# A change to a kernel

A Trainium2 kernel in raw Bass. Each change is traced through the code before it is run; then its result is given, and at the end why.

## The inputs

From the reference program:

~~~python
D_MODEL = 1024
BATCH = 1
SEQ = 256
DEPTH = 1
HEAD_DIM = 64
MIX_WIDTH = D_MODEL
A_HEADS = (MIX_WIDTH // 2) // HEAD_DIM
A_KV_HEADS = 2
B_HEADS = (MIX_WIDTH - A_HEADS * HEAD_DIM) // HEAD_DIM
B_KV_HEADS = 2
A_W = A_HEADS * HEAD_DIM
A_KV_W = A_KV_HEADS * HEAD_DIM
B_W = B_HEADS * HEAD_DIM
B_KV_W = B_KV_HEADS * HEAD_DIM
IN_WIDTH = A_W + 2 * A_KV_W + B_W + 2 * B_KV_W
Q_BLOCK = 128
WINDOW = 128
GRID_W = 64
ROPE_THETA = 10000.0
REL_BUCKETS = 32
REL_MAX_DIST = 128
N_GROUPS = 4
EXPERTS_PER_GROUP = 8
TOP_K = 2
D_EXPERT = D_MODEL // 2
EPS = 1e-6
NEG_INF = -1e30
kernel_name = "hymba_axial_window_hmoe_encoder"
_drawn_inputs = setup_inputs
def setup_inputs(seed: int = 0) -> dict:
    key = jax.random.key(seed)
    ks = jax.random.split(key, 20)
    L, D, F = DEPTH, D_MODEL, D_EXPERT
    G, E = N_GROUPS, EXPERTS_PER_GROUP
    nrm = lambda k, shape, scale: jax.random.normal(k, shape, jnp.float32) * scale
    return {
        "x": nrm(ks[0], (BATCH, SEQ, D), 1.0),
        "norm1_g": 1.0 + nrm(ks[1], (L, D), 0.02),
        "w_in": nrm(ks[2], (L, D, IN_WIDTH), D ** -0.5),
        "qn_g": 1.0 + nrm(ks[3], (L, HEAD_DIM), 0.02),
        "kn_g": 1.0 + nrm(ks[4], (L, HEAD_DIM), 0.02),
        "sink": nrm(ks[5], (L, B_HEADS), 0.5),
        "rel_bias": nrm(ks[6], (REL_BUCKETS, B_HEADS), 0.5),
        "gnorm_a": 1.0 + nrm(ks[7], (L, A_W), 0.02),
        "gnorm_b": 1.0 + nrm(ks[8], (L, B_W), 0.02),
        "w_o": nrm(ks[9], (L, MIX_WIDTH, D), MIX_WIDTH ** -0.5),
        "norm2_g": 1.0 + nrm(ks[10], (L, D), 0.02),
        "w_group": nrm(ks[11], (L, D, G), D ** -0.5),
        "b_group": nrm(ks[12], (L, G), 0.01),
        "w_expert": nrm(ks[13], (L, D, G * E), D ** -0.5),
        "b_expert": nrm(ks[14], (L, G * E), 0.01),
        "w_gate": nrm(ks[15], (L, G, E, D, F), D ** -0.5),
        "w_up": nrm(ks[16], (L, G, E, D, F), D ** -0.5),
        "w_down": nrm(ks[17], (L, G, E, F, D), F ** -0.5),
        "final_g": 1.0 + nrm(ks[18], (D,), 0.02),
    }
def setup_inputs(seed=0):
    import zlib
    import numpy as np
    out = dict(_drawn_inputs(seed))
    spreads = {}
    factors = {'kn_g': 4.1,
     'sink': 8.0,
     'gnorm_a': 9.588,
     'gnorm_b': 10.763,
     'b_group': 26.473,
     'b_expert': 34.55,
     'final_g': 8.332,
     'norm2_g': 4.556}
    for name, (base, spread) in spreads.items():
        noise = np.random.default_rng([zlib.crc32(name.encode()), seed]).standard_normal(out[name].shape)
        drawn = base * np.exp(spread * noise) if base else spread * noise
        out[name] = __import__('jax').numpy.asarray(drawn.astype(out[name].dtype))
    for name, factor in factors.items():
        out[name] = (out[name] * factor).astype(out[name].dtype)
    return out
~~~

## The kernel

This version passes the check below. Parts that the changes do not touch are left out, as marked.

~~~python
from contextlib import ExitStack
import numpy as np
import concourse.bass as bass
from concourse import mybir
F32 = mybir.dt.float32
I32 = mybir.dt.int32
BF16 = mybir.dt.bfloat16
ALU = mybir.AluOpType
ACT = mybir.ActivationFunctionType
AX_X = mybir.AxisListType.X
P = 128
D = 1024
S = 256
TT = S // P
HD = 64
KC = D // P
IN_W = 1536
WINDOW = 128
BUCKETS = 32
GRID_W = 64
GROUPS, PER_GROUP = 4, 8
EXPERTS = GROUPS * PER_GROUP
F = D // 2
FC = F // P
EPS = 1e-6
NEG = -1e30
CAP = 64
HALF_CAP = CAP // 2
SLOT = 4096
RING = 11
PIECES = FC
LAST_PIECES = ((0, 1), (2,), (3,))
FIXED = 4
WAYS = (2, 2, 4, 4, 2, 2, 4, 4, 4, 4)
UNITS = len(WAYS)
WIDE = 2 * WAYS.count(2)
assert sum(WAYS) == EXPERTS
C_ID, C_UP, C_ONE, C_IOTA = 0, 128, 256, 384
C_ORD = C_IOTA + CAP
C_TIE = C_ORD + 8
C_TIE_COL = C_TIE + EXPERTS
C_E_COL = C_TIE_COL + 1
C_ALL = C_E_COL + 1
def shape_constants():
# ... lines 45 to 52 left out
    col = np.tile(np.arange(GRID_W), S // GRID_W).astype(np.float32)[:, None] * inv
    ang = np.concatenate([row, row, col, col], -1).reshape(TT, P, HD).transpose(1, 0, 2)
    sign = np.tile(np.repeat(np.array([-1.0, 1.0], np.float32), half // 2), 2)
# ... lines 56 to 70 left out
def bcast(ap, axis, n):
    v = ap.unsqueeze(axis)
    shape = list(v.shape)
    shape[axis] = n
    return v.broadcast_to(shape)
def fill_slot(f):
    return f % RING
def fill_count(f):
    return f // RING + 1
def ways(u):
    return WAYS[u]
def first_place(u):
    return sum(WAYS[v] for v in range(u) if WAYS[v] == WAYS[u]) + (WIDE if WAYS[u] == 4 else 0)
def fill_at(u, m, a):
    return 3 * sum(WAYS[:u]) + ways(u) * m + a
FILLED_BY = {fill_at(u, m, a): (u, m) for u in range(UNITS) for m in range(3) for a in range(ways(u))}
def build_encoder(nc, x, x_cols, gain_cols, norm1_g, w_in, qn_g, kn_g, sink, rel_bias, gnorm_a, gnorm_b, w_o, norm2_g,
                  w_group, b_group, w_expert, b_expert, w_gate, w_up, w_down, final_g, consts, rope, onehot, out):
    bias_line = nc.dram_tensor("bias_line", [8, 4 * P], F32, kind="Internal").ap()
# ... lines 90 to 96 left out
    with ExitStack() as ctx:
        def sb(name, cols, dt=F32, parts=P):
            return ctx.enter_context(nc.sbuf_tensor(name, [parts, cols], dt))
        def sem(name):
            return ctx.enter_context(nc.semaphore(name))
# ... lines 102 to 187 left out
        HALVES = [(t, slice(512 * half, 512 * half + 512)) for t in range(TT) for half in range(2)]
        at = [0]
        def scratch(n):
            at[0] += n
            return region_q[:, at[0] - n:at[0]]
# ... lines 193 to 208 left out
        ps = [ctx.enter_context(nc.psum_tensor(f"bank{b}", [P, 512], F32)) for b in range(8)]
# ... lines 210 to 230 left out
        pick_ready, pick_w_ready, gathered, picks_turned, xg_act, xg_dve = map(
            sem, ("pick_ready", "pick_w_ready", "gathered", "picks_turned", "xg_act", "xg_dve"))
        gate_done, up_done, silu_done, act_done, act_turned, hT_ready = map(sem, ("gate_done", "up_done", "silu_done", "act_done", "act_turned", "hT_ready"))
        down_done, y_ready, y_second, place_ready, scattered, sc_free = map(
            sem, ("down_done", "y_ready", "y_second", "place_ready", "scattered", "sc_free"))
        ov_turned, ov_nT, ov_free, ov_in, ov_gu, ov_silu, ov_act, ov_act_turned, ov_hT, ov_y, ov_added = map(
            sem, ("ov_turned", "ov_nT", "ov_free", "ov_in", "ov_gu", "ov_silu", "ov_act", "ov_act_turned", "ov_hT", "ov_y", "ov_added"))
# ... lines 238 to 241 left out
        KV, QB, QA = range(3)
        STEPS = [(g, jg, qt) for g in (1, 0) for qt in range(TT) for jg in range(2)]
        block = ctx.enter_context(nc.Block())
        @block.sync
        def _(sp):
# ... lines 247 to 258 left out
            def load(u, m, a, expert):
                f = fill_at(u, m, a)
                s = fill_slot(f)
                src = (gate_e, up_e, down_e)[m]
                sp.dma_start(slots[s], src[bass.ds(expert, 1)].rearrange("a p n -> (a p) n")).then_inc(slot_in[s], 16)
            def wait_used(f):
                u, m = FILLED_BY[f - RING]
                sp.wait_ge((gate_done, up_done, down_done)[m], (u + 1) * (2 if m == 2 else 1))
# ... lines 267 to 285 left out
            def order_of(u):
                e0 = first_place(u)
                return [sp.value_load(expert_at[0:1, e0 + a:e0 + a + 1], min_val=0, max_val=EXPERTS - 1) for a in range(ways(u))]
# ... lines 289 to 301 left out
            def load_piece(u, m, a, k, pieces):
                f = fill_at(u, m, a)
                s = fill_slot(f)
                cols = slice(k * SLOT // pieces, (k + 1) * SLOT // pieces)
                src = (gate_e, up_e, down_e)[m]
                sp.dma_start(slots[s][:, cols], src[bass.ds(experts[a], 1), :, cols].rearrange("a p n -> (a p) n")).then_inc(
                    slot_in[s] if k == pieces - 1 else first_pieces_in, 16)
# ... lines 309 to 315 left out
            for k in range(FC):
# ... lines 317 to 321 left out
                load_piece(2, 1, 0, k, FC)
            for u in range(2, UNITS):
                if u > 2:
                    experts = order_of(u)
                for m in range(3 if u < UNITS - 1 else 2):
                    for a in range(ways(u)):
                        if fill_at(u, m, a) > fill_at(2, 1, 0):
                            wait_used(fill_at(u, m, a))
                            load(u, m, a, experts[a])
            for a in range(4):
                wait_used(fill_at(UNITS - 1, 2, a))
            for k, rows in enumerate(LAST_PIECES):
                cols = slice(rows[0] * D, (rows[-1] + 1) * D)
                for a in range(4):
                    sp.dma_start(slots[fill_slot(fill_at(UNITS - 1, 2, a))][:, cols],
                                 down_e[bass.ds(experts[a], 1), :, cols].rearrange("a p d -> (a p) d")).then_inc(last_in[k], 16)
            sp.wait_ge(flag_ready, 1)
            over = sp.value_load(over_flag[0:1, 0:1], min_val=0, max_val=1)
            with sp.If(over > 0):
                sp.wait_ge(down_done, 2 * UNITS)
                with sp.Fori(0, EXPERTS) as e:
                    sp.wait_ge(ov_free, e + 1)
# ... lines 344 to 354 left out
            def link(ins):
                n[0] += 1
                ins.then_inc(pool_chain, 1)
                pool.wait_ge(pool_chain, n[0])
            def rstd(dst, src, width, cols, ready):
                link(pool.tensor_scalar(dst, src, 1.0 / width, EPS, ALU.mult, ALU.add))
                pool.tensor_tensor(dst, dst, neg_half[:, 0:cols], ALU.pow).then_inc(ready, 1)
# ... lines 362 to 424 left out
        def _(act):
# ... lines 426 to 482 left out
            def cut_probs(s):
                act.wait_ge(probs_turned, 2 * s + 2)
                if s >= 2:
                    act.wait_ge(weighted_v, s - 1)
                act.activation(probsT[:, s % 2, 1], ps[5][:].rearrange("p (l q) -> p l q", l=4), ACT.Copy).then_inc(probsT_act, 1)
            def square_o(g, t, k):
                act.wait_ge(o_ready, k)
                w = o_sb[:, t, 512 * g:512 * g + 512]
                if (g, t) != (1, 0):
                    act.wait_ge(sso_ready, 2 * (1 - g) + t)
                act.activation(o_junk, w, ACT.Square, accum_out=sso[:, g, t:t + 1]).then_inc(sso_ready, 1)
# ... lines 494 to 534 left out
            def gathered_out(i):
                act.wait_ge(gathered, 2 * i + 1)
                act.activation(xgT[:, 0:4, :], ps[GD0][:].rearrange("p (c s) -> p c s", c=4), ACT.Copy).then_inc(xg_act, 1)
            def silu(i):
                act.wait_ge(gate_done, i + 1)
                if i > 0:
                    act.wait_ge(act_done, i)
                act.activation(silu_sb, ps[GATE][:], ACT.Silu).then_inc(silu_done, 1)
            def down_out(i):
                act.wait_ge(scattered, 4 * i + 4)
                for half in range(2):
                    act.wait_ge(down_done, 2 * i + 1 + half)
                    act.activation(y_slots[:, 512 * half:512 * half + 512], ps[GD0 + half][:], ACT.Copy).then_inc(y_ready, 1)
            gathered_out(0)
            act.wait_ge(ranks_turned, 1)
            act.activation(ranks_T[0:EXPERTS, :], ps[SC0][0:EXPERTS, :], ACT.Copy).then_inc(ranks_cut, 1)
            silu(0)
            for i in range(1, UNITS):
                gathered_out(i)
                down_out(i - 1)
                silu(i)
            act.wait_ge(scattered, 4 * UNITS)
            act.wait_ge(down_done, 2 * UNITS - 1)
            act.activation(y_slots[:, 0:512], ps[GD0][:], ACT.Copy).then_inc(y_ready, 1)
            act.wait_ge(flag_ready, 1)
            over = act.value_load(over_flag[0:1, 0:1], min_val=0, max_val=1)
# ... lines 561 to 566 left out
            for k, (t, cols) in enumerate(HALVES):
                act.wait_ge(sc_free, 4 * (UNITS - 1) + k + 3)
                act.activation(final_out[:, t, cols], h[:, t, cols], ACT.Square, accum_out=ssf[:, k:k + 1]).then_inc(ssf_ready, 1)
        @block.vector
        def _(dve):
            n = [0]
            def link(ins):
                n[0] += 1
                ins.then_inc(dve_chain, 1)
                dve.wait_ge(dve_chain, n[0])
# ... lines 577 to 611 left out
            def cut_probs(s):
                dve.wait_ge(probs_turned, 2 * s + 1)
                if s >= 2:
                    dve.wait_ge(weighted_v, s - 1)
                dve.tensor_copy(probsT[:, s % 2, 0], ps[4][:].rearrange("p (l q) -> p l q", l=4)).then_inc(probsT_dve, 1)
# ... lines 617 to 631 left out
            def mix_out(g, t, k, bank=7):
                dve.wait_ge(mix_turned, k)
                dve.tensor_tensor(mixT[:, 1 - g, t], ps[bank][:].rearrange("p (c t) -> p c t", c=4),
                                  bcast(gT[:, 8 + 4 * g:12 + 4 * g], 2, P), ALU.mult).then_inc(mixT_ready, 1)
            def add_projection(g, t, half, k, bank):
                dve.wait_ge(projected, k)
                if g == 0:
                    dve.wait_ge(h_added, 4)
                part = h[:, t, 512 * half:512 * half + 512]
                dve.scalar_tensor_tensor(part, ps[bank][:], ro[:, g, t:t + 1], part, ALU.mult, ALU.add).then_inc(h_added, 1)
            def turn_out(k, t):
                dve.wait_ge(qk_turned, k)
                dve.tensor_copy(qkT[:, 0:4, t * P:(t + 1) * P], ps[7][:].rearrange("p (b t) -> p b t", b=4)).then_inc(qkT_ready, 1)
# ... lines 645 to 706 left out
            dve.tensor_copy(hTr[:, 4:8, P:2 * P], ps[7][:].rearrange("p (c t) -> p c t", c=4)).then_inc(hTr_dve, 1)
            dve.wait_ge(rstd2_ready, 2)
            dve.wait_ge(routed, 1)
            def mark(ins):
                n[0] += 1
                ins.then_inc(dve_chain, 1)
                return n[0]
            def after(k):
                dve.wait_ge(dve_chain, k)
            for t in range(TT):
                k = mark(dve.scalar_tensor_tensor(logits[:, t, :], ps[2][:, 36 * t:36 * t + 36], rstd2[:, t:t + 1], router_b[:],
                                                  ALU.mult, ALU.add))
            gl = logits[:, :, 0:GROUPS]
            el = logits[:, :, GROUPS:GROUPS + EXPERTS].rearrange("p t (g e) -> p t g e", g=GROUPS)
            orders = bcast(bcast(order8, 1, GROUPS), 1, TT)
            after(k)
            k_max = mark(dve.tensor_reduce(m1, el, AX_X, ALU.max))
            k_g = mark(dve.tensor_reduce(gmax, gl, AX_X, ALU.max))
            after(k_max)
            k_tied = mark(dve.tensor_tensor(tied, el, bcast(m1, 3, PER_GROUP), ALU.is_equal))
            after(k_g)
            dve.tensor_tensor(g_off, gl, bcast(gmax, 2, GROUPS), ALU.subtract).then_inc(gexp_asked, 1)
            after(k_tied)
            k_tied = mark(dve.tensor_tensor(tied, tied, orders, ALU.mult))
            dve.wait_ge(gexp_asked, 1)
            k_g = mark(dve.scalar_tensor_tensor(g_hot, g_off, 0.0, bcast(order8[:, 0:GROUPS], 1, TT), ALU.is_equal, ALU.mult))
            after(k_tied)
            k_top = mark(dve.tensor_reduce(top, tied, AX_X, ALU.max))
            after(k_g)
            k_g = mark(dve.tensor_reduce(g_top, g_hot, AX_X, ALU.max))
            after(k_top)
            k_hot = mark(dve.tensor_tensor(hot1, tied, bcast(top, 3, PER_GROUP), ALU.is_equal))
            after(k_g)
            k_g = mark(dve.tensor_tensor(g_hot, g_hot, bcast(g_top, 2, GROUPS), ALU.is_equal))
            after(k_hot)
            k_rest = mark(dve.scalar_tensor_tensor(rest, hot1, NEG, el, ALU.mult, ALU.add))
            after(k_rest)
            k_max = mark(dve.tensor_reduce(m2, rest, AX_X, ALU.max))
            after(k_max)
            k_tied = mark(dve.tensor_tensor(tied, rest, bcast(m2, 3, PER_GROUP), ALU.is_equal))
            dve.tensor_tensor(e2, m2, m1, ALU.subtract).then_inc(e2_asked, 1)
            after(k_tied)
            k_tied = mark(dve.tensor_tensor(tied, tied, orders, ALU.mult))
            after(k_tied)
            k_top = mark(dve.tensor_reduce(top, tied, AX_X, ALU.max))
            after(k_top)
            k_hot = mark(dve.tensor_tensor(hot2, tied, bcast(top, 3, PER_GROUP), ALU.is_equal))
            after(k_hot)
            k_both = mark(dve.tensor_tensor(tied, hot1, hot2, ALU.add))
            after(k_both)
            dve.tensor_tensor(chosen.rearrange("p t (g e) -> p t g e", g=GROUPS), tied, bcast(g_hot, 3, PER_GROUP),
                              ALU.mult).then_inc(chosen_ready, 1)
            dve.wait_ge(gexp_ready, 1)
            k_g = mark(dve.tensor_reduce(gsum, g_exp, AX_X, ALU.add))
            dve.wait_ge(e2_ready, 1)
            k_w = mark(dve.tensor_scalar(w1, e2, 1.0, None, ALU.add))
            after(k_g)
            k_g = mark(dve.reciprocal(gw, gsum))
            after(k_w)
            k_w = mark(dve.reciprocal(w1, w1))
            after(k_g)
            k_g = mark(dve.tensor_tensor(g_share, g_hot, bcast(gw, 2, GROUPS), ALU.mult))
            after(k_g)
            k_w = mark(dve.tensor_tensor(w1, w1, g_share, ALU.mult))
            dve.wait_ge(chosen_ready, 1)
            dve.wait_ge(ranked, 1)
            link(dve.scalar_tensor_tensor(rank1, ps[1][:, 0:64].rearrange("p (t e) -> p t e", t=TT), 1.0, chosen,
                                          ALU.add, ALU.mult))
            def make_picks(ranks, e0, n_e):
                to = pick.rearrange("p t (a s) -> p t a s", a=n_e)
                rows = P // n_e
                dve.tensor_tensor(to, bcast(bcast(iota1[:, 0:rows], 1, n_e), 1, TT), bcast(ranks[:, :, bass.ds(e0, n_e)], 3, rows),
                                  ALU.is_equal).then_inc(pick_ready, 1)
            def weigh_picks(i, weights, e0, n_e):
                to = pick.rearrange("p t (a s) -> p t a s", a=n_e)
                to_w = pick_w.rearrange("p t (a s) -> p t a s", a=n_e)
                dve.wait_ge(pick_ready, i + 1)
                dve.tensor_tensor(to_w, to, bcast(weights[:, :, bass.ds(e0, n_e)], 3, P // n_e), ALU.mult).then_inc(pick_w_ready, 1)
            def gathered_out(i):
                dve.wait_ge(gathered, 2 * i + 2)
                dve.tensor_copy(xgT[:, 4:8, :], ps[GD1][:].rearrange("p (c s) -> p c s", c=4)).then_inc(xg_dve, 1)
            def hT_out(i):
                dve.wait_ge(act_turned, i + 1)
                dve.tensor_copy(hT, ps[TR][:].rearrange("p (c s) -> p c s", c=FC)).then_inc(hT_ready, 1)
            def product(i):
                dve.wait_ge(silu_done, i + 1)
                dve.wait_ge(up_done, i + 1)
                dve.tensor_tensor(act_sb, silu_sb, ps[UP][:], ALU.mult).then_inc(act_done, 1)
            def add_outputs(i):
                for k in range(4):
                    dve.wait_ge(scattered, 4 * i + k + 5)
                    part = h[:, k // 2, 512 * (k % 2):512 * (k % 2) + 512]
                    dve.tensor_tensor(part, part, ps[SC0 + k % 2][:], ALU.add).then_inc(sc_free, 1)
            def places_out(i):
                dve.wait_ge(picks_turned, i + 1)
                dve.wait_ge(scattered, 4 * i + 4)
                dve.tensor_copy(place_w, ps[PW][:, 0:256]).then_inc(place_ready, 1)
            make_picks(rank1, 0, 2)
            dve.engine_nop().then_inc(sc_free, 2)
            k_w = mark(dve.tensor_tensor(w2, w1, e2, ALU.mult))
            k_first = mark(dve.tensor_tensor(w_first, hot1, bcast(w1, 3, PER_GROUP), ALU.mult))
            after(k_w)
            k_second = mark(dve.tensor_tensor(w_second, hot2, bcast(w2, 3, PER_GROUP), ALU.mult))
            after(k_second)
            link(dve.tensor_tensor(weight.rearrange("p t (g e) -> p t g e", g=GROUPS), w_first, w_second, ALU.add))
            weigh_picks(0, weight, 0, 2)
            dve.wait_ge(counted, 1)
            dve.tensor_copy(counts, ps[TR][:, 0:32])
            dve.tensor_tensor(key_row[0:EXPERTS], ps[TR][0:EXPERTS, 0:32], tie_row, ALU.add)
            link(dve.tensor_tensor(key_col[0:EXPERTS], ps[TR][0:EXPERTS, 32:33], tie_col, ALU.add))
            link(dve.tensor_tensor(key_above[0:EXPERTS], key_row[0:EXPERTS],
                                   key_col[0:EXPERTS].broadcast_to([EXPERTS, EXPERTS]), ALU.is_ge))
            link(dve.tensor_reduce(place[0:EXPERTS], key_above[0:EXPERTS], AX_X, ALU.add))
            link(dve.tensor_scalar(wide_e[0:EXPERTS], place[0:EXPERTS], float(WIDE), float(HALF_CAP), ALU.is_le, ALU.mult))
            dve.tensor_tensor(wide_hot[0:EXPERTS], ident[0:EXPERTS, 0:EXPERTS],
                              wide_e[0:EXPERTS].broadcast_to([EXPERTS, EXPERTS]), ALU.mult)
            dve.tensor_tensor(place_hot[0:EXPERTS], iota1[0:EXPERTS, 0:EXPERTS],
                              place[0:EXPERTS].broadcast_to([EXPERTS, EXPERTS]), ALU.is_equal).then_inc(places_ready, 1)
            gathered_out(0)
            dve.wait_ge(ordered, 1)
            dve.tensor_copy(expert_at[:], ps[SC1][0:1, 128:128 + EXPERTS]).then_inc(order_ready, 1)
            dve.wait_ge(picks_turned, 1)
            make_picks(rank1, 2, 2)
            weigh_picks(1, weight, 2, 2)
            dve.wait_ge(ranks_sorted, 1)
            dve.tensor_copy(sorted_rw, ps[SC1][:, 0:128].rearrange("p (w t e) -> p w t e", w=2, t=TT)).then_inc(sorted_ready, 1)
            dve.wait_ge(sorted_ready, 1)
            link(dve.tensor_scalar(cap_e, ps[SC1][:, 192:192 + EXPERTS], float(HALF_CAP), None, ALU.add))
            link(dve.tensor_tensor(weight_over, rank1, bcast(cap_e, 1, TT), ALU.is_gt))
            dve.tensor_tensor(weight_over, weight_over, weight, ALU.mult)
            link(dve.tensor_tensor(above_cap, counts, cap_e, ALU.subtract))
            link(dve.tensor_reduce(over_max, above_cap, AX_X, ALU.max))
            dve.tensor_scalar(over_flag[0:1, 0:1], over_max[0:1, :], 0.0, None, ALU.is_gt).then_inc(flag_ready, 1)
            dve.wait_ge(flag_ready, 1)
            product(0)
            places_out(0)
            def unit_step(i):
                hT_out(i - 1)
                gathered_out(i)
                dve.wait_ge(picks_turned, i + 1)
                make_picks(rank_s, first_place(i + 1), ways(i + 1))
                weigh_picks(i + 1, weight_s, first_place(i + 1), ways(i + 1))
                product(i)
                add_outputs(i - 1)
                places_out(i)
            for i in range(1, UNITS - 1):
                unit_step(i)
            hT_out(UNITS - 2)
            gathered_out(UNITS - 1)
            add_outputs(UNITS - 2)
            places_out(UNITS - 1)
            product(UNITS - 1)
            hT_out(UNITS - 1)
            dve.wait_ge(scattered, 4 * UNITS)
            dve.wait_ge(down_done, 2 * UNITS)
            dve.tensor_copy(y_slots[:, 512:1024], ps[GD1][:]).then_inc(y_second, 1)
            add_outputs(UNITS - 1)
            over = dve.value_load(over_flag[0:1, 0:1], min_val=0, max_val=1)
            with dve.If(over > 0):
                ov_nT_sb = slots[3].rearrange("p (c t) -> p c t", c=16)
                for t in range(TT):
                    dve.wait_ge(ov_turned, t + 1)
                    for b in range(2):
                        last = dve.tensor_copy(ov_nT_sb[:, 4 * b:4 * b + 4, t * P:(t + 1) * P],
                                               ps[5 + b][:].rearrange("p (c t) -> p c t", c=4))
                    last.then_inc(ov_nT, 1)
                dve.engine_nop().then_inc(ov_free, 1)
                with dve.Fori(0, EXPERTS) as e:
                    for t in range(TT):
                        dve.wait_ge(ov_silu, e * TT + (t + 1))
                        dve.scalar_tensor_tensor(act_sb, silu_sb, weight_over[:, t, bass.ds(e, 1)], ps[1][:],
                                                 ALU.mult, ALU.mult).then_inc(ov_act, 1)
                        dve.wait_ge(ov_act_turned, e * TT + (t + 1))
                        dve.tensor_copy(hT, ps[2][:].rearrange("p (c s) -> p c s", c=FC)).then_inc(ov_hT, 1)
                        dve.wait_ge(ov_y, e * TT + (t + 1))
                        for half in range(2):
                            part = h[:, t, 512 * half:512 * half + 512]
                            last = dve.tensor_tensor(part, part, ps[3 + half][:], ALU.add)
                        last.then_inc(ov_added, 1)
                dve.wait_ge(ov_added, TT * EXPERTS)
            dve.wait_ge(final_g_in, 16)
            for t, cols in HALVES:
                dve.wait_ge(rstdf_ready, t + 1)
                dve.scalar_tensor_tensor(final_out[:, t, cols], h[:, t, cols], rstdf[:, t:t + 1], final_gb[:, cols],
                                         ALU.mult, ALU.mult).then_inc(out_ready, 1)
        @block.tensor
        def _(pe):
            def multiply_zeros(n):
                for _ in range(n):
                    pe.matmul(ps[6][:], zeros[:, 0:P], zeros[:, P:P + 512], start=True, stop=True)
            pe.wait_ge(zeros_ready, 1)
            multiply_zeros(2)
            pe.wait_ge(onehot_in, 32)
            pe.matmul(ps[7][0:8, :], relb_sb, onehot_sb, start=True, stop=True).then_inc(line_ready, 1)
            multiply_zeros(2)
            def turn(dst, srcs, done):
                for k, src in enumerate(srcs):
                    last = pe.transpose(dst[:, k * P:k * P + src.shape[0]], src, ident[0:src.shape[0], 0:src.shape[0]])
                last.then_inc(done, 1)
            def qkv(t, n, c, bank):
                if n == KV:
                    cols = w_in_sb[:, c, 512:1536].rearrange("p (g w) -> p g w", w=256)[:, 0::3, :]
                else:
                    cols = w_in_sb[:, c, 768:1280] if n == QB else w_in_sb[:, c, 0:512]
                return pe.matmul(ps[bank][:], xT[:, c, t * P:(t + 1) * P], cols, start=(c == 0), stop=(c == KC - 1))
            for c in range(KC):
                pe.wait_ge(xT_ready, c + 1)
                pe.wait_ge(w_in_in[c], 16)
                qkv(0, KV, c, 0)
                qkv(1, KV, c, 1)
                last = qkv(0, QB, c, 2)
            last.then_inc(qkv_done, 1)
            for c in range(KC):
                last = qkv(1, QB, c, 3)
            last.then_inc(qkv_done, 1)
            def global_q(t, chunks):
                for c in chunks:
                    last = qkv(t, QA, c, 7)
                if c == KC - 1:
                    last.then_inc(qkv_done, 1)
            def pair_cols(t, b):
                return qk[:, t, 2 * b:2 * b + 2, :].rearrange("p a d -> p (a d)")
            def scores(s):
                g, jg, qt = STEPS[s]
                if s == 0:
                    pe.wait_ge(qkT_ready, 2)
                if s == 1:
                    pe.wait_ge(qkv_cut, 4)
                if s == 2:
                    pe.wait_ge(qkT_ready, 4)
                if s >= 2:
                    pe.wait_ge(max_ready if STEPS[s - 2][0] else probs_ready, s - 1)
                for j in range(2):
                    for half in range(2):
                        rows = slice(64 * half, 64 * half + 64)
                        last = pe.matmul(ps[2 * (s % 2) + half][:, 256 * j:256 * j + 256],
                                         qkT[rows, 5 * g + 2 * jg + j, qt * P:(qt + 1) * P],
                                         qkT[rows, 5 * g + 4, :], start=True, stop=True)
                last.then_inc(scored, 1)
            def turn_probs(s):
                pe.wait_ge(probs_ready, s + 1)
                for kt in range(TT):
                    if s >= 1:
                        pe.wait_ge((probsT_dve, probsT_act)[kt], s)
                    for l in range(4):
                        last = pe.transpose(ps[4 + kt][:, l * P:(l + 1) * P], probs[:, s % 2, l, kt * P:(kt + 1) * P], ident)
                    last.then_inc(probs_turned, 1)
            def weigh_v(s):
                g, jg, qt = STEPS[s]
                pe.wait_ge(probsT_dve, s + 1)
                pe.wait_ge(probsT_act, s + 1)
                if s >= 1:
                    pe.wait_ge(o_ready, s)
                for l in range(4):
                    for kt in range(TT):
                        last = pe.matmul(ps[6][:, 65 * l:65 * l + 65], probsT[:, s % 2, kt, l, :],
                                         v_sb[:, kt, 2 * g + l // 2, :], start=(kt == 0), stop=(kt == TT - 1))
                last.then_inc(weighted_v, 1)
            def turn_mix(g, t, bank):
                pe.wait_ge(o_ready, 4 * (1 - g) + 2 * t + 2)
                turn(ps[bank], [o_sb[:, t, 512 * g + c * P:512 * g + (c + 1) * P] for c in range(4)], mix_turned)
            def project(g, t, half, bank):
                for c in range(4 * g, 4 * g + 4):
                    last = pe.matmul(ps[bank][:], mixT[:, 1 - g, t, c - 4 * g, :], w_o_sb[g][:, c - 4 * g, 512 * half:512 * half + 512],
                                     start=(c == 4 * g), stop=(c == 4 * g + 3))
                last.then_inc(projected, 1)
                return last
            pe.wait_ge(consts_in, 16)
            pe.wait_ge(qkv_cut, 3)
            turn(ps[4], [pair_cols(0, b) for b in range(5, 9)], qk_turned)
            turn(ps[5], [pair_cols(t, 9) for t in range(TT)], qk_turned)
            global_q(0, range(0, 4))
            scores(0)
            scores(1)
            turn(ps[6], [pair_cols(1, b) for b in range(5, 9)], qk_turned)
            pe.wait_ge(k_roped, 1)
            turn(ps[5][:, 256:512], [pair_cols(t, 4) for t in range(TT)], qk_turned)
            global_q(0, range(4, 8))
            pe.wait_ge(qkT_ready, 4)
            for s in range(8):
                turn_probs(s)
                if s == 2:
                    pe.wait_ge(roped, 1)
                    pe.wait_ge(qkv_cut, 6)
                    turn(ps[7], [pair_cols(0, b) for b in range(0, 4)], qk_turned)
                if s == 3:
                    turn_mix(1, 0, 7)
                if s >= 1:
                    weigh_v(s - 1)
                if s == 2:
                    pe.wait_ge(qkT_ready, 5)
                if s == 4:
                    pe.wait_ge(roped, 2)
                    pe.wait_ge(h_added, 1)
                    turn(ps[7], [pair_cols(1, b) for b in range(0, 4)], qk_turned)
                    pe.wait_ge(qkT_ready, 6)
                if s + 2 < 8:
                    scores(s + 2)
                if s == 0:
                    pe.wait_ge(qkv_cut, 5)
                    global_q(1, range(0, 4))
                if s == 1:
                    global_q(1, range(4, 8))
                if s == 3:
                    pe.wait_ge(mixT_ready, 1)
                    pe.wait_ge(w_o_in[1], 16)
                    project(1, 0, 0, 7)
                if s == 4:
                    project(1, 0, 1, 7)
                if s == 5:
                    pe.wait_ge(h_added, 2)
                    turn_mix(1, 1, 7)
                if s == 6:
                    pe.wait_ge(mixT_ready, 2)
                    project(1, 1, 0, 7)
            turn_mix(0, 0, 0)
            pe.wait_ge(h_added, 3)
            project(1, 1, 1, 7)
            weigh_v(7)
            pe.wait_ge(w_o_in[0], 16)
            pe.wait_ge(mixT_ready, 3)
            project(0, 0, 0, 1)
            turn_mix(0, 1, 4)
            project(0, 0, 1, 2)
            pe.wait_ge(mixT_ready, 4)
            project(0, 1, 0, 3)
            def turn_h(t, b):
                pe.wait_ge(h_added, 5 + 2 * t + b)
                turn(ps[4 + 2 * t + b], [h[:, t, c * P:(c + 1) * P] for c in range(4 * b, 4 * b + 4)], h_turned)
            def router_logits(t, chunks):
                for c in chunks:
                    last = pe.matmul(ps[2][:, 36 * t:36 * t + 36], hTr[:, c, t * P:(t + 1) * P], router_w[:, c, :],
                                     start=(c == 0), stop=(c == KC - 1))
                return last
            turn_h(0, 0)
            turn_h(0, 1)
            project(0, 1, 1, 0)
            turn_h(1, 0)
            pe.wait_ge(hTr_act, 2)
            pe.wait_ge(router_ready, 1)
            router_logits(0, range(KC))
            turn_h(1, 1)
            pe.wait_ge(hTr_act, 3)
            router_logits(1, range(0, 4))
            pe.wait_ge(hTr_dve, 1)
            router_logits(1, range(4, 8)).then_inc(routed, 1)
            for _ in range(4):
                pe.matmul(ps[0][:, 0:448], ident, cst[:, 0:448], start=True, stop=True)
            pe.wait_ge(chosen_ready, 1)
            pe.matmul(ps[1][:, 0:32], upper, chosen[:, 0, :], start=True, stop=True)
            pe.matmul(ps[1][:, 32:64], upper, chosen[:, 1, :], start=True, stop=False)
            pe.matmul(ps[1][:, 32:64], ones, chosen[:, 0, :], start=False, stop=True).then_inc(ranked, 1)
            pe.matmul(ps[TR][:, 0:32], ones, chosen[:, 0, :], start=True, stop=False)
            pe.matmul(ps[TR][:, 0:32], ones, chosen[:, 1, :], start=False, stop=True)
            pe.matmul(ps[TR][0:EXPERTS, 32:33], chosen[:, 0, :], ones[:, 0:1], start=True, stop=False)
            pe.matmul(ps[TR][0:EXPERTS, 32:33], chosen[:, 1, :], ones[:, 0:1], start=False, stop=True).then_inc(counted, 1)
            def gather_half(i, b):
                if b == 0:
                    pe.wait_ge(pick_ready, i + 1)
                for c in range(4):
                    for t in range(TT):
                        last = pe.matmul(ps[GD0 + b][:, c * P:(c + 1) * P], hn[:, t, 4 * b + c, :], pick[:, t, :],
                                         start=(t == 0), stop=(t == TT - 1))
                last.then_inc(gathered, 1)
            def turn_picks(i):
                pe.wait_ge(pick_w_ready, i + 1)
                if i > 0:
                    pe.wait_ge(place_ready, i)
                for t in range(TT):
                    last = pe.transpose(ps[PW][:, t * P:(t + 1) * P], pick_w[:, t, :], ident)
                last.then_inc(picks_turned, 1)
            def expert_rows(n_e, a):
                return slice(P // n_e * a, P // n_e * (a + 1))
            def landed(f):
                pe.wait_ge(slot_in[fill_slot(f)], 16 * fill_count(f))
            def products(i, n_e, f, bank, done, pieces=None, every=2):
                pe.wait_ge(xg_act, i + 1)
                pe.wait_ge(xg_dve, i + 1)
                for a in range(n_e):
                    landed(f + a)
                for c in range(KC):
                    for a in range(n_e):
                        rows = expert_rows(n_e, a)
                        last = pe.matmul(ps[bank][rows, :], xgT[:, c, rows], slots[fill_slot(f + a)][:, c * F:(c + 1) * F],
                                         start=(c == 0), stop=(c == KC - 1))
                    if pieces and (c + 1) % every == 0 and c < KC - 1:
                        last.then_inc(pieces, 1)
                last.then_inc(done, 1)
            def turn_act(i):
                pe.wait_ge(act_done, i + 1)
                for c in range(FC):
                    last = pe.transpose(ps[TR][:, c * P:(c + 1) * P], act_c[:, c, :], ident)
                last.then_inc(act_turned, 1)
            def down_chunk(n_e, f, half, c):
                for a in range(n_e):
                    rows = expert_rows(n_e, a)
                    last = pe.matmul(ps[GD0 + half][rows, :], hT[:, c, rows],
                                     slots[fill_slot(f + a)][:, c * D + 512 * half:c * D + 512 * half + 512],
                                     start=(c == 0), stop=(c == FC - 1))
                return last
            def down(i, n_e, f, after):
                pe.wait_ge(hT_ready, i + 1)
                for a in range(n_e):
                    landed(f + a)
                for half in range(2):
                    pe.wait_ge((xg_act, xg_dve)[half], after + 1)
                    for c in range(FC):
                        last = down_chunk(n_e, f, half, c)
                    last.then_inc(down_done, 1)
            def first_down():
                pe.wait_ge(hT_ready, 1)
                for a in range(2):
                    landed(fill_at(0, 2, a))
                pe.wait_ge(xg_act, 2)
                pe.wait_ge(xg_dve, 2)
                for c in range(FC):
                    for half in range(2):
                        last = down_chunk(2, fill_at(0, 2, 0), half, c)
                        if c == FC - 1:
                            last.then_inc(down_done, 1)
                    if c < FC - 1:
                        last.then_inc(down_pieces, 1)
            def scatter(i):
                pe.wait_ge(y_ready, 2 * i + (1 if i == UNITS - 1 else 2))
                pe.wait_ge(place_ready, i + 1)
                for k in range(4):
                    if i == UNITS - 1 and k == 1:
                        pe.wait_ge(y_second, 1)
                    pe.wait_ge(sc_free, 4 * i + k + 1)
                    last = pe.matmul(ps[SC0 + k % 2][:], place_w[:, (k // 2) * P:(k // 2 + 1) * P],
                                     y_slots[:, 512 * (k % 2):512 * (k % 2) + 512], start=True, stop=True)
                    last.then_inc(scattered, 1)
                return last
            pe.wait_ge(hn_ready, 2)
            gather_half(0, 0)
            gather_half(0, 1)
            pe.wait_ge(places_ready, 1)
            pe.matmul(ps[SC1][0:1, 128:128 + EXPERTS], expert_col, place_hot[0:EXPERTS], start=True, stop=True).then_inc(ordered, 1)
            turn_picks(0)
            for k in range(2 * TT):
                last = pe.transpose(ps[SC0][0:EXPERTS, k * P:(k + 1) * P], (rank1, weight)[k // TT][:, k % TT, :], ident)
            last.then_inc(ranks_turned, 1)
            products(0, 2, fill_at(0, 0, 0), GATE, gate_done, gate_pieces)
            pe.wait_ge(ranks_cut, 1)
            pe.wait_ge(order_ready, 1)
            pe.matmul(ps[SC1][:, 192:192 + EXPERTS], ones[0:EXPERTS], wide_hot[0:EXPERTS], start=True, stop=True)
            for k in range(2 * TT):
                last = pe.matmul(ps[SC1][:, EXPERTS * k:EXPERTS * (k + 1)], ranks_T[0:EXPERTS, k * P:(k + 1) * P],
                                 place_hot[0:EXPERTS], start=True, stop=True)
            last.then_inc(ranks_sorted, 1)
            products(0, 2, fill_at(0, 1, 0), UP, up_done, up_half, KC // 2)
            pe.nop().then_inc(scattered, 4)
            turn_act(0)
            for i in range(1, UNITS):
                gather_half(i, 0)
                gather_half(i, 1)
                turn_picks(i)
                if i == 2:
                    pe.wait_ge(first_pieces_in, 16 * 2 * ((PIECES - 1) + 1 + (FC - 1)))
                if i == 1:
                    first_down()
                else:
                    down(i - 1, ways(i - 1), fill_at(i - 1, 2, 0), i)
                products(i, ways(i), fill_at(i, 0, 0), GATE, gate_done)
                if i == UNITS - 1:
                    scatter(i - 1)
                products(i, ways(i), fill_at(i, 1, 0), UP, up_done)
                if i < UNITS - 1:
                    scatter(i - 1)
                turn_act(i)
            pe.wait_ge(hT_ready, UNITS)
            for k, rows in enumerate(LAST_PIECES):
                pe.wait_ge(last_in[k], 16 * 4)
                for c in rows:
                    for half in range(2):
                        last = down_chunk(4, fill_at(UNITS - 1, 2, 0), half, c)
                        if c == FC - 1:
                            last.then_inc(down_done, 1)
            scatter(UNITS - 1)
            pe.wait_ge(flag_ready, 1)
            over = pe.value_load(over_flag[0:1, 0:1], min_val=0, max_val=1)
            with pe.If(over > 0):
                ov_nT_sb = slots[3].rearrange("p (c t) -> p c t", c=16)
                for t in range(TT):
                    if t:
                        pe.wait_ge(ov_nT, t)
                    else:
                        pe.wait_ge(sc_free, 4 * UNITS + 2)
                    for b in range(2):
                        for c in range(4):
                            last = pe.transpose(ps[5 + b][:, c * P:(c + 1) * P], hn[:, t, 4 * b + c, :], ident)
                    last.then_inc(ov_turned, 1)
                pe.wait_ge(ov_nT, TT)
                with pe.Fori(0, EXPERTS) as e:
                    pe.wait_ge(ov_in, e * 48 + 48)
                    for t in range(TT):
                        for bank in range(2):
                            for c in range(KC):
                                last = pe.matmul(ps[bank][:], ov_nT_sb[:, c, t * P:(t + 1) * P],
                                                 slots[bank][:, c * F:(c + 1) * F], start=(c == 0), stop=(c == KC - 1))
                        last.then_inc(ov_gu, 1)
                        pe.wait_ge(ov_act, e * TT + (t + 1))
                        for c in range(FC):
                            last = pe.transpose(ps[2][:, c * P:(c + 1) * P], act_c[:, c, :], ident)
                        last.then_inc(ov_act_turned, 1)
                        pe.wait_ge(ov_hT, e * TT + (t + 1))
                        for half in range(2):
                            for c in range(FC):
                                last = pe.matmul(ps[3 + half][:], hT[:, c, :],
                                                 slots[2][:, c * D + 512 * half:c * D + 512 * half + 512],
                                                 start=(c == 0), stop=(c == FC - 1))
                        last.then_inc(ov_y, 1)
                        pe.wait_ge(ov_added, e * TT + (t + 1))
                    pe.nop().then_inc(ov_free, 1)
            pe.nop()
_INS = ["x", "norm1_g", "w_in", "qn_g", "kn_g", "sink", "rel_bias", "gnorm_a", "gnorm_b", "w_o", "norm2_g",
        "w_group", "b_group", "w_expert", "b_expert", "w_gate", "w_up", "w_down", "final_g"]
def kernel(**inputs):
    import numpy as _np
    import concourse.bacc as _bacc
    from concourse import mybir as _mybir
    from concourse.bass_utils import run_bass_kernel_spmd as _run
    nc = _bacc.Bacc("TRN2", target_bir_lowering=False, num_devices=1, dynamic_dma_scratch_size=1024)
    arrays, args = {}, []
    consts, rope, onehot = shape_constants()
    x_cols = inputs["x"][0].reshape(S, KC, P).transpose(2, 1, 0)
    gain_cols = _np.concatenate([inputs[n][0].reshape(-1, P).T for n in ("norm1_g", "gnorm_a", "gnorm_b", "norm2_g")], 1)
    every = [("x", inputs["x"]), ("x_cols", x_cols), ("gain_cols", gain_cols)]
    every += [(n, inputs[n]) for n in _INS[1:]] + [("consts", consts), ("rope", rope), ("onehot", onehot)]
    for name, value in every:
        a = _np.ascontiguousarray(value)
        arrays[f"in_{name}_dram"] = a
        args.append(nc.dram_tensor(f"in_{name}_dram", a.shape, _mybir.dt.from_np(a.dtype), kind="ExternalInput").ap())
    out = nc.dram_tensor("out_dram", (1, S, D), F32, kind="ExternalOutput").ap()
    build_encoder(nc, *args, out)
    r = _run(nc, [arrays], core_ids=[0])
    return r.results[0]["out_dram"]
~~~

## The check

Each version is built for the chip and then run in the instruction-level simulator with its race detector on. The run must end, and the outputs must be finite and agree with the reference within bounds. A version can fail by a data race, a semaphore race, a deadlock, NaN or inf, wrong values, a read of memory that it has not written, or a refusal by the build. The simulator fills memory that was never written with NaN and refuses most reads of bytes that still belong to an earlier tile.

## Change 1, to the kernel above

~~~diff
--- before.py
+++ after.py
@@ -839,20 +839,22 @@
             dve.tensor_scalar(over_flag[0:1, 0:1], over_max[0:1, :], 0.0, None, ALU.is_gt).then_inc(flag_ready, 1)
             dve.wait_ge(flag_ready, 1)
             product(0)
-            places_out(0)
             def unit_step(i):
                 hT_out(i - 1)
                 gathered_out(i)
+                if i > 1:
+                    add_outputs(i - 2)
+                places_out(i - 1)
                 dve.wait_ge(picks_turned, i + 1)
                 make_picks(rank_s, first_place(i + 1), ways(i + 1))
                 weigh_picks(i + 1, weight_s, first_place(i + 1), ways(i + 1))
                 product(i)
-                add_outputs(i - 1)
-                places_out(i)
             for i in range(1, UNITS - 1):
                 unit_step(i)
             hT_out(UNITS - 2)
             gathered_out(UNITS - 1)
+            add_outputs(UNITS - 3)
+            places_out(UNITS - 2)
             add_outputs(UNITS - 2)
             places_out(UNITS - 1)
             product(UNITS - 1)
@@ -1156,24 +1158,24 @@
             last.then_inc(ranks_sorted, 1)
             products(0, 2, fill_at(0, 1, 0), UP, up_done, up_half, KC // 2)
             pe.nop().then_inc(scattered, 4)
-            turn_act(0)
             for i in range(1, UNITS):
                 gather_half(i, 0)
+                turn_act(i - 1)
                 gather_half(i, 1)
-                turn_picks(i)
                 if i == 2:
                     pe.wait_ge(first_pieces_in, 16 * 2 * ((PIECES - 1) + 1 + (FC - 1)))
                 if i == 1:
                     first_down()
                 else:
                     down(i - 1, ways(i - 1), fill_at(i - 1, 2, 0), i)
+                if i > 1:
+                    scatter(i - 2)
                 products(i, ways(i), fill_at(i, 0, 0), GATE, gate_done)
+                turn_picks(i)
                 if i == UNITS - 1:
                     scatter(i - 1)
                 products(i, ways(i), fill_at(i, 1, 0), UP, up_done)
-                if i < UNITS - 1:
-                    scatter(i - 1)
-                turn_act(i)
+            turn_act(UNITS - 1)
             pe.wait_ge(hT_ready, UNITS)
             for k, rows in enumerate(LAST_PIECES):
                 pe.wait_ge(last_in[k], 16 * 4)
~~~

### Trace

1. The diff, hunk by hunk.
   - DVE, before `unit_step`: `places_out(0)` leaves. It touches bank PW, `place_w`, `place_ready`, `scattered` and `picks_turned`.
   - DVE, `unit_step(i)`: `add_outputs(i - 2)` (for i > 1) and `places_out(i - 1)` now sit after `gathered_out(i)`. The old calls at the end leave.
   - DVE, tail: `add_outputs(UNITS - 3)` and `places_out(UNITS - 2)` are added.
   - PE: `turn_act(0)` moves behind `gather_half(1, 0)`, and generally `turn_act(i - 1)` stands between the two gather halves (TR, `act_turned`, `act_done`).
   - PE: `turn_picks(i)` moves behind the gate products (PW).
   - PE: `scatter(i - 2)` is placed after the down product of i-1. The old `scatter(i - 1)` for i < 9 leaves, and with it a wait on `y_ready`. `turn_act(9)` follows the loop.

2. Does the `place_ready` / `picks_turned` circle close? At i = 1, DVE runs `hT_out(0)` (`act_turned` 1), `gathered_out(1)` (`gathered` 4) and `places_out(0)` (`picks_turned` 1, `scattered` 4 from the nop), giving `place_ready` 1. It then waits for `picks_turned` 2. PE reaches `turn_picks(1)` after `first_down` and gate(1); its waits are `pick_w_ready` 2 and `place_ready` 1. Both are met before DVE blocks, so the circle is open.

3. Middle trip, i = 5.
   - PE `scatter(3)` wants `y_ready` 8, `place_ready` 4 and `sc_free` 13 to 16.
   - `place_ready` 4 is `places_out(3)`, in `unit_step(4)`.
   - `sc_free` is 2 + 4·3 = 14 after `add_outputs(2)`; 15 and 16 come from `add_outputs(3)` in `unit_step(5)`, which stands before that step's wait for `picks_turned` 6.
   - `y_ready` 8 is ACT `down_out(3)`, which wants `scattered` 16 (the nop plus scatters 0 to 2) and `down_done` 8.
   - DVE `places_out(4)` wants `scattered` 20, which `scatter(3)` completes.
   Every wait is met.

4. Last trip, i = 9. PE runs down(8), `scatter(7)`, gate(9), `turn_picks(9)` (`place_ready` 9), `scatter(8)`, up(9), `turn_act(9)`. DVE runs `add_outputs(7)`, `places_out(8)` (`scattered` 36 = 4 + 32), `add_outputs(8)`, `places_out(9)` (`scattered` 40), `product(9)`. `scatter(8)` needs `place_ready` 9 and `y_ready` 18. ACT `down_out(8)` needs `scattered` 36, met by `scatter(7)`. No cycle. The weight slots are consumed in the same order, down(i-1), gate(i), up(i), so the `wait_used` counts stay reachable.

5. Buffers of the moved activation turn. Could `product(i)` overwrite `act_sb` while `turn_act(i - 1)` reads it? `product(i)` waits `up_done` i+1, and PE issues up(i) after `turn_act(i - 1)`; the Trainium skill on TensorE says matmuls start and complete in program order. Closed. TR: `turn_act(i)` follows a down that waited `hT_ready` i, so the previous `hT_out` has read it. hT: `hT_out(i - 1)` waits for `act_turned` i, issued after down(i-2). GATE and UP: `turn_act(i - 1)` waits `act_done` i ahead of the new products, and that `product` waited for `silu_done`. Closed.

6. `pick`, `pick_w`, PW and `place_w`. `make_picks` in `unit_step(i)` waits `picks_turned` i+1, which follows both gathers and the turn of i. PW is rewritten by `turn_picks(i)` only after `place_ready` i. `place_w` is rewritten by `places_out(i - 1)` only after `scattered` 4i, the end of `scatter(i - 2)`. SC0 is protected at `scatter(0)` by the earlier `ranks_cut` wait, and SC1 by `place_ready` 1, issued after the SC1 reads. Closed.

7. GD0 and GD1 hold both gather results and down results. Before the last unit the down results are read by ACT:
   `act.activation(y_slots[:, 512 * half:512 * half + 512], ps[GD0 + half][:], ACT.Copy).then_inc(y_ready, 1)`.
   Before the change, `scatter(0)`, with `pe.wait_ge(y_ready, 2 * i + ...)` = 2, ran at the end of trip 1, ahead of `gather_half(2, 0)`. Now `scatter(0)` runs in trip 2, after both gather halves and down(1). Does another wait hold `gather_half(2, 0)` until `down_out(0)` has read GD0?

8. Everything PE waits on up to `gather_half(2, 0)`:
   - `first_down`: `hT_ready` 1, `slot_in` of its two loads, `xg_act` 2, `xg_dve` 2. `xg_act` 2 comes from ACT `gathered_out(1)`, which ACT runs before `down_out(0)`, so it says nothing about that read.
   - gate(1) and up(1): the same xg counts and `slot_in` loads. Those come from DMAs issued in the lines left out, and likely say nothing about that read either.
   - `turn_picks(1)`: `pick_w_ready` 2 and `place_ready` 1. DVE reaches these through `silu_done` 1, `up_done` 1, `act_turned` 1, `gathered` 4 and `scattered` 4.
   - `gather_half(2, 0)`: `pick_ready` 3. DVE issues that `make_picks` after `picks_turned` 2 and before `product(1)`, so `silu_done` 2 is not behind it.
   ACT's order is `gathered_out(1)`, `down_out(0)`, `silu(1)`. The first ACT event after the GD0 read that returns to PE is `silu_done` 2, through `product(1)` and `act_done` 2. PE meets it in `turn_act(1)`, one call after `gather_half(2, 0)`.

9. GD1 for comparison: `gather_half(2, 1)` stands behind `turn_act(1)`. `act_done` 2 implies `silu(1)` complete, which follows `down_out(0)` in ACT's strict FIFO queue. The second half is therefore covered and only the first is exposed. The first matmul of `gather_half(2, 0)` uses `start=True` and replaces bank GD0, so a late `down_out(0)` would read gathered columns as y.

10. Repetition: `gather_half(3, 0)` waits `pick_ready` 4. The PE waits before it include `y_ready` 2 (from `scatter(0)`) and `act_done` 2, while `down_out(1)` yields `y_ready` 3 and 4. The same gap opens on every trip from 2 to 9. Two up and gate product groups normally give ACT ample time, so the values may well come out right, but no semaphore imposes the order. The Trainium skill's PSUM page asks for such a guard per bank and quadrant; a PE write beside an ACT read is a collision if they overlap.

11. Weighing. The counts of steps 2 to 4 reach the end, so no deadlock precedes the fault. Steps 5 and 6 close. What remains is the PE write of GD0 in `gather_half(2, 0)` against the ACT read of GD0 in `down_out(0)`, unordered on every schedule. The removed `y_ready` wait before the gather was what ordered it. The race detector is expected to report this pair first; wrong values would need an actual late read and rank second.

Verdict before the run: it fails with a data race (chance of passing: 5 in 100).

### Result

The version failed with a data race.

~~~text
PsumBankConflict: PSUM bank conflict (core 0): PE WRITE(bank2) and the earlier Activation READ(bank2) both use PSUM bank 2, partitions 0-31, and nothing orders them: the earlier instruction is Activation instruction #87 and engine PE is only synchronized with Activation instructions through #86.
Prior Instruction I-1018 : ACT Activation wait:S[down_done]>=1 out=[dt.float32@region_x_set+1024:[[2048, 128], [1, 512]]] in=[dt.float32@bank2_set:[[512, 128], [1, 512]], 0, 1, 0] func=ActivationFunctionType.Copy  update:S[y_ready]++1
Current Instruction I-2343 :  PE Matmult wait:S[pick_ready]>=3 out=[dt.float32@bank2_set:[[512, 128], [1, 128]]] in=[dt.float32@region_q_set+1536:[[2560, 128], [1, 128]], dt.float32@region_t_set:[[2560, 128], [1, 128]]] start_tensor_calc=True stop_tensor_calc=False tile_size=(128, 128) tile_position=(0, 0) 
~~~

## Trying a fix

Steps 7, 8 and 10 found this fault: bank2 is GD0, I-1018 is `down_out(0)` reading its first half, I-2343 opens `gather_half(2, 0)` after `pick_ready` 3. The lost `y_ready` wait must return on every trip from 2, ahead of the gather.

~~~diff
--- before.py
+++ after.py
@@ -1160,4 +1160,6 @@
             pe.nop().then_inc(scattered, 4)
             for i in range(1, UNITS):
+                if i > 1:
+                    pe.wait_ge(y_ready, 2 * i - 2)
                 gather_half(i, 0)
                 turn_act(i - 1)
~~~

`y_ready` 2i-2 means both reads of `down_out(i - 2)` are complete, so both gather banks are free. The risk is a deadlock. That call needs `down_done` 2i-2 and `scattered` 4i-4; `down(i - 2)` and, from trip 3, `scatter(i - 3)` stand in trip i-1, and the nop supplies the first 4. At trip 9 the count is 16. The scatters keep their new places. A fault in left-out aliases could still show, but the counts close. Chance of passing: 88 in 100.

The patched version passed the check.

The run confirms that the message is gone and that the counts close; it was not run on a chip. The patch cures the fault on trips 2 to 9. At 2i-2 the first half waits for the GD1 read too, giving up that overlap. "must return" is too strong: `turn_act(i - 1)` ahead of `gather_half(i, 0)` would order both reads through `act_done` i, untested.

## Why change 1 failed

The deciding rule, that one bank and quadrant needs an order between two engines, stands in the Trainium skill on PSUM: the chip neither arbitrates nor stalls, and an overlap raises an error and corrupts the read. Before the change `y_ready` 2 in `scatter(0)` and `act_done` 2 in `turn_act(1)`, both in trip 1, each gave that order. Whether a chip's timing meets the overlap is not run.

The trace in hindsight. The forecast was right. Step 8 decided it, naming the reported pair, and step 9 rightly clears GD1 through `act_done` 2.

Step 8 has a false claim: "Everything PE waits on up to `gather_half(2, 0)`". The list leaves out `pick_ready` 2 in `gather_half(1, 0)`, `act_done` 1 in `turn_act(0)` and every earlier wait. None covers the GD0 read, since `act_done` 1 rests on `silu_done` 1, which precedes `down_out(0)`, so the finding stands. Step 8's "The first ACT event after the GD0 read that returns to PE is `silu_done` 2" is right only in the order in which PE meets the counts. In ACT's own order `y_ready` 2 comes before it, but PE waits for that count in `scatter(0)`, after `turn_act(1)`.

Step 9 is wrong that the first matmul of `gather_half(2, 0)` "replaces bank GD0". It writes 128 of the bank's 512 columns, as the message shows, and `start=True` clears the written-bits of the bank, not its data. The four column groups of that half together replace the bank.

Step 11 is also wrong to say that the removed `y_ready` wait "was what ordered it". Before the change `turn_act(1)` also stood ahead of `gather_half(2, 0)`, and by step 9's own argument its `act_done` 2 covered the same read. The fault needed both moves.

The counts of steps 3, 4 and 6 recount correctly. The patched version settles for the checker that the moved turns and scatters neither deadlock nor race. Step 10's gap on trips 3 to 9 was not reported separately, but the repair's wait covers it.

To carry over. When a scatter is moved later in a software pipeline, or another call that waits behind the same reader is moved with it, check whether any wait that covers the evacuation still stands before PE reuses the PSUM bank, and trace each half of the next write to that bank back to the reader.
